# A change to a kernel

A Trainium2 kernel in raw Bass. Each change is traced through the code before it is run; then its result is given, and at the end why.

## The inputs

From the reference program:

~~~python
D_MODEL = 1024
BATCH = 1
SEQ = 512
DEPTH = 2
DEC_BATCH = 8
DEC_SEQ = 4
PAST_LEN = 4096
PAGE_SIZE = 128
N_EVEN = (DEPTH + 1) // 2
N_ODD = DEPTH // 2
N_VMIX = max(N_ODD - 1, 0)
MIX_A = D_MODEL // 2
H_A = 4
DV_A = MIX_A // H_A
DK_A = DV_A // 2
KA_DIM = H_A * DK_A
GK_RANK = 16
GK_NORM = 16.0
MIX_B = D_MODEL - MIX_A
H_B = 4
DV_B = MIX_B // H_B
N_B = 128
KB_DIM = H_B * N_B
SPLIT_SIZES = (KA_DIM, KA_DIM, MIX_A, MIX_A, GK_RANK, KB_DIM, KB_DIM, MIX_B, MIX_B)
IN_EVEN = sum(SPLIT_SIZES)
CHUNK = 64
LB_FLOOR = 1e-20
N_C = 64
H_C = D_MODEL // N_C
D_DECAY_LORA = 64
D_AAA_LORA = 64
D_MV_LORA = 32
D_GATE_LORA = 128
FFN_DIM = -(-8 * D_MODEL // (3 * 256)) * 256
PLE_DIM = 256
RMS_EPS = 1e-6
GN_EPS = 64e-5
kernel_name = 'gla_hgrn2_rwkv7_hybrid_step'
~~~

The reference program's inputs, by name, type and shape:

~~~text
x_prompt: float32 [1, 512, 1024]
x_sample: float32 [8, 4, 1024]
p_prompt: float32 [2, 1, 512, 256]
p_sample: float32 [2, 8, 4, 256]
state_gla: float32 [1, 8, 4, 64, 128]
state_hgrn: float32 [1, 8, 4, 128, 128]
state_rwkv: float32 [1, 8, 16, 64, 64]
state_shift: float32 [1, 8, 1024]
norm_mix: float32 [2, 1024]
norm_ffn: float32 [2, 1024]
norm_ple: float32 [2, 1024]
norm_final: float32 [1024]
w_in_even: float32 [1, 1024, 3600]
w_gk2: float32 [1, 16, 256]
b_gk: float32 [1, 256]
gla_norm: float32 [1, 128]
hgrn_gamma: float32 [1, 512]
hgrn_norm: float32 [1, 128]
w_out_even: float32 [1, 1024, 1024]
rw_mu: float32 [1, 6, 1024]
rw_wr: float32 [1, 1024, 1024]
rw_wk: float32 [1, 1024, 1024]
rw_wv: float32 [1, 1024, 1024]
rw_wo: float32 [1, 1024, 1024]
rw_w0: float32 [1, 1024]
rw_w1: float32 [1, 1024, 64]
rw_w2: float32 [1, 64, 1024]
rw_a0: float32 [1, 1024]
rw_a1: float32 [1, 1024, 64]
rw_a2: float32 [1, 64, 1024]
rw_v0: float32 [0, 1024]
rw_v1: float32 [0, 1024, 32]
rw_v2: float32 [0, 32, 1024]
rw_g1: float32 [1, 1024, 128]
rw_g2: float32 [1, 128, 1024]
rw_kk: float32 [1, 1024]
rw_ka: float32 [1, 1024]
rw_rk: float32 [1, 16, 64]
rw_lnw: float32 [1, 1024]
rw_lnb: float32 [1, 1024]
w_ffn_gate: float32 [2, 1024, 2816]
w_ffn_up: float32 [2, 1024, 2816]
w_ffn_down: float32 [2, 2816, 1024]
w_ple: float32 [2, 256, 1024]
w_ple_gate: float32 [2, 1024, 1024]
~~~

## The kernel

This version passes the check below. Parts that the changes do not touch are left out, as marked.

~~~python
from contextlib import ExitStack
import numpy as np
import concourse.bass as bass
from concourse import mybir
F32 = mybir.dt.float32
F32R = mybir.dt.float32r
ACT = mybir.ActivationFunctionType
ALU = mybir.AluOpType
ds = bass.ds
P = 128
D = 1024
KT = D // P
# ... lines 13 to 44 left out
    def at(self, step):
        if self.known is not None:
            return self.sem, self.known[self.name, step]
        return self.sem, 1
# ... lines 49 to 51 left out
VCOL = {}
# ... lines 53 to 64 left out
    return np.concatenate(masks + [scan_resets(CE), p // ST == np.arange(NB)[None, :]], 1).astype(np.float32)
def scan_resets(chunk):
    t = np.arange(T)
    keep = np.where(t < TP, t % chunk != 0, t % ST != 0)
    return np.broadcast_to(keep, (P, T))
def odd_tables():
    p, t = np.arange(P)[:, None], np.arange(CO)[None, :]
    s = p % CO
    same_head = p // NC == np.arange(P)[None, :] // NC
    halves = []
    for level in range(1, 6):
        m = 1 << (level - 1)
        halves.append((s // (2 * m) == t // (2 * m)) & (s % (2 * m) < m) & (t % (2 * m) >= m))
    prompt = [s < t, s <= t]
    sample = [(s < t) & (s // ST == t // ST), (s <= t) & (s // ST == t // ST)]
    head = [(2 * k + p // NC) == np.arange(HC)[None, :] for k in range(KT)]
    batch = [s // ST == np.arange(NB)[None, :]]
    return np.concatenate([scan_resets(CO), same_head] + halves + prompt + sample + head + batch, 1).astype(np.float32)
def head_spread():
    return (np.arange(HC)[:, None] == np.arange(D)[None, :] // NC).astype(np.float32)
TABC = 1104
def trunk(nc, a, o, known, seen, stop=99):
    ctx = ExitStack()
    with ctx:
        def sb(name, shape, dt=F32):
            return ctx.enter_context(nc.sbuf_tensor(name, shape, dt))
        def sem(name):
            return ctx.enter_context(nc.semaphore(name))
        class Section:
            def __init__(self, name):
                def signal(by):
                    return Signal(sem(f"{name}_{by}"), f"{name}_{by}", seen, known)
                self.pe, self.act, self.dve = signal("pe"), signal("act"), signal("dve")
                self.pool, self.dma = signal("pool"), signal("dma")
        hT = sb("hT", [P, KT, T])
        xs_byte = (nc.sbuf_base + 31) // 32 * 32
        xs = sb("x_split", [P, 2 * KT * T], F32R)
        xh = xs[:, 0:KT * T].rearrange("p (k t) -> p k t", k=KT)
        xl = xs[:, KT * T:2 * KT * T].rearrange("p (k t) -> p k t", k=KT)
# ... lines 104 to 114 stand in the diff
        mix = sb("mix", [P, MIXC])
        ps = ctx.enter_context(nc.psum_tensor("ps", [P, 8, 512], F32))
        def col(name, i=0):
            half, at, _ = VCOL[name]
            return vec[:, half, at + i:at + i + 1]
        raw_in = [sem("slabA_loaded"), sem("slabB_loaded")]
        head_ok = [sem("slabA_head"), sem("slabB_head")]
        rest_ok = [sem("slabA_rest"), sem("slabB_rest")]
        mm_ok = [sem("productA"), sem("productB")]
        bank_free = [sem("banksA_read"), sem("banksB_read")]
        x_free = sem("input_tile_read")
        def W(name, layer):
            return a[name][layer]
        w_in = W("w_in_even", 0)
        stages = {}
        order = []
        def stage(name, n, units):
            stages[name] = (n, units)
            order.append(name)
        X = (xh, xl)
        stage("v_a", 2, [(w_in, EVEN_IN["v_a"], 256, 0, KT, X), (w_in, EVEN_IN["v_a"] + 128, 256, 0, KT, X)])
        stage("i_b", 2, [(w_in, EVEN_IN["i_b"], 256, 0, KT, X), (w_in, EVEN_IN["i_b"] + 128, 256, 0, KT, X)])
        stage("gk", 1, [(w_in, EVEN_IN["gk"], 0, 0, KT, X)])
        for name, n in (("f_b", 2), ("k_a", 1), ("q_a", 1), ("q_b", 2), ("g_a", 2), ("g_b", 2)):
            stage(name, n, [(w_in, EVEN_IN[name], 256, 0, KT, X), (w_in, EVEN_IN[name] + 128, 256, 0, KT, X)])
        stage("w_out", 4, [(W("w_out_even", 0), 0, 256, 0, KT, X), (W("w_out_even", 0), 128, 256, 0, KT, X)])
        base = mix_byte
        hid = nc.alloc_sbuf_tensor_at("hidden_split", [P, 2, FT, T], F32R, offset=base)
        ple = nc.alloc_sbuf_tensor_at("ple_split", [P, 2, PLE // P, T], F32R, offset=base + 4 * 2 * FT * T)
        MIXF = 2 * FT * T + 2 * (PLE // P) * T
        PLEW = 17600
        plew = nc.alloc_sbuf_tensor_at("ple_weight_split", [P, 2, PLE // P, D], F32R, offset=base + 4 * PLEW)
        plew_raw = nc.alloc_sbuf_tensor_at("ple_weight_raw", [P, PLE // P, D], F32, offset=base + 4 * 24000)
        def tail_stages(i):
            for half in range(2):
                c = half * FT * P
                stage(f"up{i}{half}", FT, [(W("w_ffn_gate", i), c, 128, 0, KT, X), (W("w_ffn_up", i), c, 128, 0, KT, X)])
                stage(f"down{i}{half}", 4, [(W("w_ffn_down", i), 0, 256, c, FT, (hid[:, 0], hid[:, 1])),
                                            (W("w_ffn_down", i), 128, 256, c, FT, (hid[:, 0], hid[:, 1]))])
# ... lines 154 to 161 left out
        stage("rw_o", 4, [(W("rw_wo", 0), 0, 256, 0, KT, X), (W("rw_wo", 0), 128, 256, 0, KT, X)])
        tail_stages(1)
        used = {}
# ... lines 165 to 179 left out
        def sp_stage(sp, name):
            n, units = stages[name]
            def load(i):
                for s, (w, c, step, row, kt, _) in enumerate(units):
# ... lines 184 to 190 left out
                with sp.Fori(0, n) as i:
                    load(i)
            else:
                for i in range(n):
                    load(i)
        def act_head(act, name, s, i):
            use, kt = used[name][s] + i, stages[name][1][s][4]
            act.wait_ge(raw_in[s], 16 * use + 16)
            act.wait_ge(mm_ok[s], use)
            act.activation(wh[:, s, 0:kt * P], raw[:, s, 0:kt * P], ACT.Copy).then_inc(head_ok[s], 1)
        def dve_rest(dve, name, s, i):
            use, kt = used[name][s] + i, stages[name][1][s][4]
            dve.wait_ge(head_ok[s], use + 1)
            dve.tensor_tensor(wl[:, s, 0:kt * P], raw[:, s, 0:kt * P], wh[:, s, 0:kt * P].bitcast(F32),
                              ALU.subtract).then_inc(rest_ok[s], 1)
        def ahead(split, eng, name, s, i, last):
            if not last:
                split(eng, name, s, i + 1)
                return
            at = order.index(name) + 1
            while at < len(order) and len(stages[order[at]][1]) <= s:
                at += 1
            if at < len(order):
                split(eng, order[at], s, 0)
        def unit_products(pe, name, i, s, ready=None, freed=False):
            _, _, _, _, kt, (uh, ul) = stages[name][1][s]
            use = used[name][s] + i
            pe.wait_ge(head_ok[s], use + 1)
            pe.wait_ge(rest_ok[s], use + 1)
            pe.wait_ge(bank_free[s], use)
            for k in range(kt):
                if ready is not None:
                    ready(pe, k)
                for w, x, first in ((wh, uh, True), (wh, ul, False), (wl, uh, False)):
                    for h in range(2):
                        mm = pe.matmul(ps[:, 2 * s + h, 0:TH], w[:, s, k * P:(k + 1) * P],
                                       x[:, k, h * TH:(h + 1) * TH], start=first and k == 0,
                                       stop=k == kt - 1 and w is wl)
# ... lines 229 to 234 stand in the diff
                for s in range(len(units)):
                    unit_products(pe, name, i, s, freed=freed and last and s == len(units) - 1)
            first = 0
            if ready is not None:
                for s in range(len(units)):
                    unit_products(pe, name, 0, s, ready if s == 0 else None, freed and n == 1)
                first = 1
            each(pe, n, name, products, first)
        def out2(s):
            return ps[:, 2 * s:2 * s + 2, 0:TH]
        def two(ap):
            return ap.rearrange("p (h t) -> p h t", h=2)
        def cols(at, *shape):
            n = int(np.prod(shape))
            ap = mix[:, at:at + n]
            if len(shape) == 2:
                return ap.rearrange("p (a b) -> p a b", a=shape[0])
            if len(shape) == 3:
                return ap.rearrange("p (a b c) -> p a b c", a=shape[0], b=shape[1])
            return ap
        xtok = cols(0, 5, D)
        vrow = cols(5 * D, 2, P)
        vT = cols(0, KT, T)
        gate = cols(8 * T, KT, T)
        qq = cols(16 * T, KTILES, T)
        kk = cols(22 * T, KTILES, T)
        lg = cols(28 * T, KTILES, T)
        vtok = cols(34 * T, 5, D)
        ktok = cols(34 * T + 5 * D, 5, KTILES * P)
        soft = cols(34 * T + 5 * D, KTILES, T)
        pT = cols(34 * T + 5 * D + 5 * KTILES * P, 8, 5, CE)
        qk = cols(0, LEVELS, T)
        ee = cols(LEVELS * T, 2, T)
        oT = cols(22 * T, KT, T)
        sq = cols(34 * T, 2, T)
        rstd = cols(36 * T, 2, T)
        nrm = cols(38 * T, 2, T)
        lrT = cols(34 * T + 5 * D, T)
        wgk2 = cols(34 * T + 5 * D + 3300, HA * DKA)
        lbs = cols(34 * T + 5 * D + 5 * KTILES * P + 2500, 40)
        alias = nc.alloc_sbuf_tensor_at("even_scratch", [P, 8704], F32, offset=xs_byte)
# ... lines 276 to 434 left out
        E3 = Section("even_scores")
# ... lines 436 to 598 left out
        def pool_scores(pool):
            pool.wait_ge(*E2.dve.at(f"b{KTILES - 1}"))
            for n, (kt, level) in enumerate(steps):
# ... lines 602 to 604 left out
                if n >= 2:
                    pool.wait_ge(*E3.dve.at(f"qk{n - 2}"))
                pool.tensor_tensor(e[:, :, 0, :], mid, b[:, :, 0, :], ALU.subtract)
                pool.tensor_tensor(e[:, :, 1, :], b[:, :, 1, :], mid, ALU.subtract).then_inc(*E3.pool.done(f"e{n}"))
            for kt in range(KTILES):
                b, e = lg[:, kt, :], ee[:, kt % 2, :]
                if kt >= 2:
                    pool.wait_ge(*E3.dve.at(f"kh{kt - 2}"))
                else:
                    pool.wait_ge(*E3.dve.at(f"qk{len(steps) - 2 + kt}"))
# ... lines 615 to 618 left out
                ins.then_inc(*E3.pool.done(f"eh{kt}"))
        def dve_scores(dve):
            dve.wait_ge(mm_ok[0], used["w_out"][0])
            dve.wait_ge(mm_ok[1], used["w_out"][1])
            dve.wait_ge(*E2.dve.at(f"b{KTILES - 1}"))
            def factors(n):
                kt, level = steps[n]
                e, z = halves_of(ee[:, n % 2, :], level), halves_of(qk[:, level - 1, :], level)
                dve.wait_ge(*E3.act.at(f"e{n}"))
                if kt > 0:
                    dve.wait_ge(*E3.pe.at(f"g{heads_of[kt - 1][-1]}"))
                dve.tensor_tensor(z[:, :, 0, :], e[:, :, 0, :], halves_of(kk[:, kt, :], level)[:, :, 0, :], ALU.mult)
                dve.tensor_tensor(z[:, :, 1, :], e[:, :, 1, :], halves_of(qq[:, kt, :], level)[:, :, 1, :],
                                  ALU.mult).then_inc(*E3.dve.done(f"qk{n}"))
            def masked(j):
                h = jobs[j][1]
                b0 = 4 * (j % 2)
                dve.wait_ge(*E3.pe.at(f"g{h}"))
                if j > 0:
                    dve.wait_ge(*E3.dve.at(f"ps{jobs[j - 1][1]}"))
                for q in range(4):
# ... lines 640 to 643 left out
                    if q == 3:
                        dve.wait_ge(*E3.dve.at(f"a{h}_1"))
                    dve.tensor_tensor(out.rearrange("p (l c t) -> p l c t", l=nl, c=4),
                                      ps[:, b0 + q, 0:nl * 256].rearrange("p (l c t) -> p l c t", l=nl, c=4), m,
                                      ALU.mult).then_inc(*E3.dve.done(f"m{h}_{q}"))
                    if q > 0:
                        dve.wait_ge(*E3.dve.at(f"m{h}_{q}"))
                        if q > 1:
                            dve.wait_ge(*E3.dve.at(f"a{h}_{q - 1}"))
                        dve.tensor_tensor(mt[:, 0, 0:nl * 256], mt[:, 0, 0:nl * 256], out, ALU.add).then_inc(
                            *E3.dve.done(f"a{h}_{q}"))
                dve.wait_ge(*E3.dve.at(f"a{h}_3"))
                dve.tensor_tensor(pT[:, h, 0:4, :], mt[:, 0, 0:256].rearrange("p (c t) -> p c t", c=4),
                                  mt[:, 0, 256:512].rearrange("p (c t) -> p c t", c=4), ALU.add).then_inc(
                    *E3.dve.done(f"p{h}"))
                dve.tensor_tensor(mt[0:TS, 1, 0:96].rearrange("p (l t) -> p l t", l=3),
                                  ps[0:TS, b0 + 3, 256:352].rearrange("p (l t) -> p l t", l=3),
                                  lvmask[0:TS, 0:3, 0:TS], ALU.mult).then_inc(*E3.dve.done(f"s{h}"))
                dve.wait_ge(*E3.dve.at(f"s{h}"))
                dve.tensor_tensor(mt[0:TS, 1, 0:32], mt[0:TS, 1, 0:32], mt[0:TS, 1, 32:64], ALU.add).then_inc(
                    *E3.dve.done(f"s2{h}"))
                dve.wait_ge(*E3.dve.at(f"s2{h}"))
                dve.tensor_tensor(pT[0:TS, h, 4, 0:TS], mt[0:TS, 1, 0:32], mt[0:TS, 1, 64:96], ALU.add).then_inc(
                    *E3.dve.done(f"ps{h}"))
# ... lines 668 to 680 left out
            for kt in range(KTILES):
                b, e = lg[:, kt, :], ee[:, kt % 2, :]
                dve.wait_ge(*E3.act.at(f"eq{kt}"))
                dve.tensor_tensor(kk[:, kt, :], kk[:, kt, :], e, ALU.mult).then_inc(*E3.dve.done(f"kh{kt}"))
                dve.tensor_tensor(qq[:, kt, :], qq[:, kt, :], b, ALU.mult)
                dve.tensor_copy(ebl[:, kt, 0:NCE], b[:, 0:TP].rearrange("p (n c) -> p n c", c=CE)[:, :, CE - 1])
                dve.tensor_copy(ebl[:, kt, NCE:NCE + NB], b[:, TP:T].rearrange("p (n c) -> p n c", c=ST)[:, :, ST - 1]
                                ).then_inc(*E3.dve.done(f"qh{kt}"))
        def act_scores(act):
            for n in range(len(steps)):
                act.wait_ge(*E3.pool.at(f"e{n}"))
                w = span(steps[n][1])
                act.activation(ee[:, n % 2, 0:w], ee[:, n % 2, 0:w], ACT.Exp).then_inc(*E3.act.done(f"e{n}"))
            for kt in range(KTILES):
                act.wait_ge(*E3.pool.at(f"eh{kt}"))
                act.activation(ee[:, kt % 2, :], ee[:, kt % 2, :], ACT.Exp)
                act.activation(lg[:, kt, :], lg[:, kt, :], ACT.Exp).then_inc(*E3.act.done(f"eq{kt}"))
        def pe_scores(pe):
            for s in range(2):
                pe.wait_ge(bank_free[s], used["w_out"][s])
            pe.wait_ge(*E2.dve.at("qb"))
            pe.wait_ge(*E2.dve.at("kb3"))
            for j, (kt, h) in enumerate(jobs):
                _, r0, dk = rows(h)
                b0 = 4 * (j % 2)
                if j >= 2:
                    pe.wait_ge(*E3.dve.at(f"ps{jobs[j - 2][1]}"))
                for level in range(LEVELS + 1):
                    left = kk[r0:r0 + dk, kt, :] if level == 0 else qk[r0:r0 + dk, level - 1, :]
                    right = qq[r0:r0 + dk, kt, :] if level == 0 else left
                    if level:
                        pe.wait_ge(*E3.dve.at(f"qk{steps.index((kt, level))}"))
                    for c in range(NCE):
                        at = (level % 2) * 256 + (c // 2) * CE
                        mm = pe.matmul(ps[64 * (c % 2):64 * (c % 2) + CE, b0 + level // 2, at:at + CE],
                                       left[:, c * CE:(c + 1) * CE], right[:, c * CE:(c + 1) * CE],
                                       start=True, stop=True)
                    if level <= 2:
                        at = 256 + 32 * level
                        pe.matmul(ps[0:TS, b0 + 3, at:at + TS], left[:, TP:T], right[:, TP:T], start=True, stop=True)
                mm.then_inc(*E3.pe.done(f"g{h}"))
        gla_out, hgrn_out, out_sem = sem("gla_sample_out"), sem("hgrn_sample_out"), sem("outputs_out")
        prompt_out = sem("even_prompt_states_out")
        loads4 = [Signal(sem(f"even_states{i}"), f"even_states{i}", seen, known) for i in range(KTILES)]
# ... lines 725 to 735 stand in the diff
            pe.wait_ge(*E4.act.at(f"kt{KTILES - 1}"))
            pe.wait_ge(*E3.dve.at(f"qh{KTILES - 1}"))
            for c in range(NCE):
                b0 = 4 * (c % 2)
                r, tt = 64 * (c % 2), c // 2
                if c >= 2:
                    pe.wait_ge(*E4.act.at(f"o{c - 2}"))
                    pe.wait_ge(*E4.dve.at(f"s{c - 2}_{KTILES - 1}"))
                for h in range(8):
                    kt, r0, dk = rows(h)
                    mm = pe.matmul(ps[r0:r0 + dk, b0 + 1 + kt // 4, (kt % 4) * DV:(kt % 4 + 1) * DV],
                              ktok[r:r + CE, tt, kt * P + r0:kt * P + r0 + dk],
                              vtok[r:r + CE, tt, h * DV:(h + 1) * DV], start=True, stop=True)
                mm.then_inc(*E4.pe.done(f"s{c}"))
                for h in range(8):
                    mm = pe.matmul(ps[:, b0, h * CE:(h + 1) * CE], vtok[r:r + CE, tt, h * DV:(h + 1) * DV],
                                   pT[r:r + CE, h, tt, :], start=h == 0, stop=c == 0, skip_group_check=True)
                if c > 0:
                    even, odd = [0, 2], [1, 3]
                    for i, h in enumerate((even if r == 0 else odd) + [4, 5, 6, 7] + (odd if r == 0 else even)):
                        kt, r0, dk = rows(h)
                        pe.wait_ge(*E4.dve.at(f"s{c - 1}_{kt}"))
                        if i == 6:
                            pe.wait_ge(*E4.pe.at(f"rows{c}"))
                        mm = pe.matmul(ps[:, b0, h * CE:(h + 1) * CE], state[c % 2][r0:r0 + dk, kt, :],
                                       qq[r0:r0 + dk, kt, c * CE:(c + 1) * CE], start=False, stop=True,
                                       skip_group_check=True)
                        if i == 5:
                            mm.then_inc(*E4.pe.done(f"rows{c}"))
                mm.then_inc(*E4.pe.done(f"o{c}"))
            pe.wait_ge(*E4.act.at(f"o{NCE - 1}"))
            pe.wait_ge(*E4.dve.at(f"s{NCE - 1}_{KTILES - 1}"))
            for kt in range(KTILES):
                b0 = 4 * (kt % 2)
                pe.wait_ge(*loads4[kt].at(f"ss{kt}"))
                if kt >= 2:
                    pe.wait_ge(*E4.dve.at(f"ss{kt - 2}"))
                for h in heads_of[kt]:
                    _, r0, dk = rows(h)
                    pe.wait_ge(*E4.pool.at(f"vx{h}"))
                    for g in range(2):
                        mm = pe.matmul(ps[r0:r0 + dk, b0 + g, :], ktok[0:TS, 4, kt * P + r0:kt * P + r0 + dk],
# ... lines 778 to 780 left out
                for h in heads_of[kt]:
                    _, r0, dk = rows(h)
# ... lines 783 to 791 left out
        def act_chunks(act):
            for j in range(KTILES):
                b0 = 2 * (j % 4)
# ... lines 795 to 797 left out
                act.activation(ktok[:, 0:4, j * P:(j + 1) * P], ps[:, b0, :].rearrange("p (c k) -> p c k", c=4),
                               ACT.Copy)
                act.activation(ktok[0:TS, 4, j * P:(j + 1) * P], ps[0:TS, b0 + 1, 0:P], ACT.Copy).then_inc(
# ... lines 801 to 805 left out
            act.wait_ge(*E4.dve.at(f"s{NCE - 1}_{KTILES - 1}"))
# ... lines 807 to 815 left out
        def dve_chunks(dve):
            for c in range(NCE):
                b0 = 4 * (c % 2)
                for kt in range(KTILES):
                    src = ps[:, b0 + 1 + kt // 4, (kt % 4) * DV:(kt % 4 + 1) * DV]
                    dve.wait_ge(*E4.pe.at(f"s{c}"))
                    if c == 0:
                        dve.tensor_copy(state[1][:, kt, :], src).then_inc(*E4.dve.done(f"s{c}_{kt}"))
                        continue
                    dve.wait_ge(*E4.dve.at(f"s{c - 1}_{kt}"))
                    if c > 1:
                        dve.wait_ge(*E4.pe.at(f"o{c - 1}"))
                    dve.scalar_tensor_tensor(out=state[(c + 1) % 2][:, kt, :], in0=state[c % 2][:, kt, :], scalar=ebl[:, kt, c:c + 1],
                                             in1=src, op0=ALU.mult, op1=ALU.add).then_inc(*E4.dve.done(f"s{c}_{kt}"))
            for kt in range(KTILES):
                b0 = 4 * (kt % 2)
# ... lines 832 to 838 left out
                dve.tensor_tensor(new, new, ps[:, b0:b0 + 2, :], ALU.add).then_inc(*E4.dve.done(f"ss{kt}"))
        def pool_chunks(pool):
            pool.wait_ge(mm_ok[0], used["w_out"][0])
            pool.wait_ge(mm_ok[1], used["w_out"][1])
# ... lines 843 to 853 left out
            pool.wait_ge(*E3.dve.at(f"ps{HA + HB - 1}"))
            pool.wait_ge(*E3.dve.at(f"qh{KTILES - 1}"))
# ... lines 856 to 956 left out
        out_even = add_stage("w_out", gate_ready, norm_f0)
# ... lines 958 to 975 left out
        def tail_of(i):
# ... lines 977 to 989 left out
            def pe_in(pe):
                pe.wait_ge(*S.dma.at("p"))
                for tt in range(5):
                    n = P if tt < 4 else TS
                    bank = 4 + tt if tt < 2 else 6 + tt % 2
                    if tt == 4:
                        pe.wait_ge(*S.dve.at("t2"))
                    for k in range(2):
                        mm = pe.transpose(ps[:, bank, k * n:(k + 1) * n], ptok[0:n, tt, k * P:(k + 1) * P],
                                          ident[0:n, 0:n])
                    mm.then_inc(*S.pe.done(f"t{tt}"))
            def dve_in(dve):
                for tt in range(5):
                    n = P if tt < 4 else TS
                    bank = 4 + tt if tt < 2 else 6 + tt % 2
                    dve.wait_ge(*S.pe.at(f"t{tt}"))
                    dve.tensor_copy(pf[:, :, tt * P:tt * P + n],
                                    ps[:, bank, 0:2 * n].rearrange("p (k t) -> p k t", k=2)).then_inc(
# ... lines 1008 to 1011 left out
                dve.wait_ge(*S.act.at("wh"))
                dve.tensor_tensor(plew[:, 1, :, :], plew_raw[:, :, :], plew[:, 0, :, :].bitcast(F32), ALU.subtract).then_inc(
                    *S.dve.done("wl"))
            def act_split(act):
# ... lines 1016 to 1018 left out
                act.activation(plew[:, 0, :, :], plew_raw[:, :, :], ACT.Copy).then_inc(*S.act.done("wh"))
# ... lines 1020 to 1153 left out
        small = nc.alloc_sbuf_tensor_at("odd_small", [P, 8704], F32, offset=xs_byte)
# ... lines 1155 to 1158 left out
        quad = nc.alloc_sbuf_tensor_at("odd_quad", [P, 8704], F32, offset=xs_byte)
# ... lines 1160 to 1179 left out
        def act_mix2(act):
# ... lines 1181 to 1186 left out
            for i in range(KT):
                act.wait_ge(*O0.pe.at(f"w2{i}"))
                b0 = 2 * (i % 2)
                if i >= 2:
                    act.wait_ge(*O0.dve.at(f"a{i - 2}"))
                act.activation(two((t1, t2)[i % 2]), ps[:, b0:b0 + 2, 0:TH], ACT.Sigmoid, bias=col("rw_w0", i)).then_inc(
                    *O0.act.done(f"w{i}"))
                act.wait_ge(*O0.pe.at(f"a2{i}"))
                act.activation(two((e1, e2)[i % 2]), ps[:, 4 + b0:6 + b0, 0:TH], ACT.Sigmoid, bias=col("rw_a0", i)).then_inc(
# ... lines 1196 to 1237 left out
        def pe_mix(pe):
# ... lines 1239 to 1253 left out
            for i in range(KT):
                b0 = 2 * (i % 2)
                if i >= 2:
                    pe.wait_ge(*O0.act.at(f"a{i - 2}"))
                for w, x, b, name in ((w2, lw_, b0, "w2"), (a2, la_, 4 + b0, "a2")):
# ... lines 1259 to 1454 left out
        def spots(q):
            js, _, ncp, _ = quad_shape(q)
            return [(2 * par + g, cp, g, i) for cp in range(ncp) for i in range(KT) for par in range(min(2, len(js)))
                    for g in range(2)]
        def level_count(q):
            return 5 if q < QUADS else 2
        def blocks(ap, q):
            js, pr, ncp, _ = quad_shape(q)
            return ap[0:pr, 0:256 * ncp].rearrange("p (c t) -> p c t", t=CO)
        def at_block(ap, tile, cp, i):
            c = (cp * KT + i) * CO
            return ap[32 * tile:32 * tile + 32, c:c + CO]
        vus = [vu, mix[:, 21760:23808].rearrange("p (c g i v) -> p c g i v", c=2, g=2, i=KT)]
        scs = [sc, quad[:, 2048:4096].rearrange("p (c g i t) -> p c g i t", c=2, g=2, i=KT)]
        xTs = [xT, mix[:, 23808:24320]]
        kb_by_token = mix[:, 0:8704].rearrange("p (i n c) -> p i n c", i=KT, n=NCO)
        kb_sample = mix[:, 24320:25344].rearrange("p (i g c) -> p i g c", i=KT, g=2)
        read_by = {}
        def key_rows(q, cp, i, g):
            return kb_by_token[:, i, 4 * q + 2 * cp + g, :] if q < QUADS else kb_sample[:, i, g, :]
        def parts_of(q):
            ncp = quad_shape(q)[2]
            parts = [("sc", (cp, g), "dve") for cp in range(ncp) for g in range(2)]
            parts += [("vt", 0, "act"), ("vt", 1, "dve")]
            keys = [("kt", j, "act") for j in range(2 * ncp)]
            for level in range(2, level_count(q) + 1):
                parts.append(("P", level, "act"))
                parts += keys[0:1]
                parts.append(("X", level, "dve"))
                parts += keys[1:2]
                keys = keys[2:]
            if q >= 3:
                parts += [("st", b, "dve" if b % 2 else "act") for b in range(4 * q - 12, 4 * q - 8)]
            if q == QUADS:
                parts.append(("rts", 0, "dve"))
            return [(kind, x, by, k % 2) for k, (kind, x, by) in enumerate(parts)]
        def part_name(q, kind, x):
            return {"sc": lambda: f"sc{q}{x[0]}{x[1]}", "st": lambda: f"st{x}", "rts": lambda: "rts"}.get(
# ... lines 1493 to 1498 stand in the diff
                for s in range(2):
                    pe.wait_ge(bank_free[s], used["rw_o"][s])
                pe.wait_ge(*O1.dve.at("s16"))
            for kind, x, by, bank in parts_of(q):
                if bank in read_by:
                    pe.wait_ge(*read_by[bank]())
# ... lines 1505 to 1513 stand in the diff
                elif kind == "vt":
                    for i in range(4):
                        mm = pe.transpose(out[0:nt, i * P:(i + 1) * P], vF[:, 4 * x + i, q * P:q * P + nt], ident[:, :])
                elif kind == "kt":
                    n = 4 * q + 2 * (x // 2)
                    for i in range(4):
# ... lines 1520 to 1530 stand in the diff
                                       at_block(xTs[q % 2], tile, cp, i), start=True, stop=True)
                elif kind == "st":
                    r = slice(64 * (x % 2), 64 * (x % 2) + 64)
                    pe.wait_ge(slot_in[x % 2], 16 * (x // 2 + 1))
                    for i in range(KT):
                        mm = pe.transpose(out[:, i * NC:(i + 1) * NC], lio[r, i * P:(i + 1) * P], ident[r, r])
                else:
                    pe.wait_ge(*O2.act.at("st6"))
                    pe.wait_ge(*O2.dve.at("st7"))
                    for b in range(NB):
                        for i in range(KT):
                            for g in range(2):
                                r = slice(64 * g, 64 * g + 64)
                                o2 = out[r, i * 64:(i + 1) * 64].rearrange("p (s t) -> p s t", s=2)
                                mm = pe.matmul(o2[:, :, b * ST:(b + 1) * ST], hs[r, i, b, :],
                                               qr[r, i, NCO - 1, :, b * ST:(b + 1) * ST], start=True, stop=True)
                mm.then_inc(*O2.pe.done(part_name(q, kind, x)))
                read_by[bank] = lambda by=by, q=q, kind=kind, x=x: taken(by, q, kind, x)
                yield
        def act_prepare(act, q):
            js, pr, ncp, nt = quad_shape(q)
            for kind, x, by, bank in parts_of(q):
                if by == "act":
                    name = part_name(q, kind, x)
                    act.wait_ge(*O2.pe.at(name))
                    if kind == "vt":
                        for j in js:
                            act.activation(
                                vus[q % 2][64 * (j % 2):64 * (j % 2) + 32, j // 2, :, 0:4, :].rearrange("p g i v -> p i g v"),
                                ps[32 * j:32 * j + 32, bank, :].rearrange("p (i g v) -> p i g v", i=4, g=2),
                                ACT.Copy).then_inc(*O2.act.done(name if j == js[-1] else f"vt{q}_{j}"))
                    elif kind == "kt":
                        half = slice(4 * (x % 2), 4 * (x % 2) + 4)
                        n = 4 * q + 2 * (x // 2)
                        dst = kb_by_token[0:pr, half, n:n + 2, :] if q < QUADS else kb_sample[0:pr, half, :, :]
                        act.activation(dst, ps[0:pr, bank, :].rearrange("p (i g c) -> p i g c", i=4, g=2),
                                       ACT.Copy).then_inc(*O2.act.done(name))
                    elif kind == "P":
                        act.activation(pp[0:pr, 0:256 * ncp], ps[0:pr, bank, 0:256 * ncp], ACT.Copy).then_inc(
                            *O2.act.done(name))
                    else:
                        act.activation(hs[:, :, x, :], ps[:, bank, :].rearrange("p (i v) -> p i v", i=KT),
                                       ACT.Copy).then_inc(*O2.act.done(name))
                yield
        def dve_prepare(dve, q):
            js, pr, ncp, nt = quad_shape(q)
# ... lines 1577 to 1580 left out
            if q == 0:
                for k in range(4):
                    r = slice(32 * k, 32 * k + 32)
# ... lines 1584 to 1586 left out
            for kind, x, by, bank in parts_of(q):
                if by == "dve":
                    name = part_name(q, kind, x)
                    dve.wait_ge(*O2.pe.at(name))
                    if kind == "sc":
                        dve.tensor_tensor(scs[q % 2][0:pr, x[0], x[1], :, :],
                                          ps[0:pr, bank, :].rearrange("p (i t) -> p i t", i=KT),
                                          scm[0:pr, q // QUADS, :].unsqueeze(1).to_broadcast([pr, KT, 64]),
                                          ALU.mult).then_inc(*O2.dve.done(name))
                        if x == (ncp - 1, 1):
                            dve.wait_ge(*O2.dve.at(name))
                            for par in range(min(2, len(js))):
                                for g in range(2):
                                    k = 2 * par + g
                                    mm = dve.tensor_copy(
                                        aT[32 * k:32 * k + 32, 0:256 * ncp].rearrange("p (c i t) -> p c i t", c=ncp, i=KT),
                                        scs[q % 2][64 * par + 32:64 * par + 64, 0:ncp, g, :, 0:CO])
                            mm.then_inc(*O2.dve.done(f"aT{q}"))
                            dve.wait_ge(*O2.dve.at(f"aT{q}"))
                            dve.tensor_tensor(blocks(bT, q), blocks(aT, q), halving(1), ALU.mult).then_inc(
                                *O2.dve.done(f"b{q}1"))
                            dve.wait_ge(*O2.dve.at(f"b{q}1"))
                            dve.tensor_tensor(blocks(xTq, q), id32[0:pr].unsqueeze(1).to_broadcast([pr, nb, CO]),
                                              blocks(bT, q), ALU.subtract).then_inc(*O2.dve.done(f"X{q}1"))
                            next_level(dve, q, 2)
                    elif kind == "vt":
                        for j in js:
                            dve.tensor_copy(
                                vus[q % 2][64 * (j % 2):64 * (j % 2) + 32, j // 2, :, 4:8, :].rearrange("p g i v -> p i g v"),
                                ps[32 * j:32 * j + 32, bank, :].rearrange("p (i g v) -> p i g v", i=4, g=2)).then_inc(
                                *O2.dve.done(name if j == js[-1] else f"vt{q}_{j}"))
                    elif kind == "X":
                        dve.tensor_tensor(xTq[0:pr, 0:32 * nb], xTq[0:pr, 0:32 * nb], ps[0:pr, bank, 0:32 * nb],
                                          ALU.subtract).then_inc(*O2.dve.done(name))
                        if x < level_count(q):
                            next_level(dve, q, x + 1)
                    elif kind == "st":
                        dve.tensor_copy(hs[:, :, x, :], ps[:, bank, :].rearrange("p (i v) -> p i v", i=KT)).then_inc(
                            *O2.dve.done(name))
                    else:
                        dve.tensor_copy(rts, ps[:, bank, :].rearrange("p (i s t) -> p i s t", i=KT, s=2)).then_inc(
                            *O2.dve.done(name))
                yield
        def next_level(dve, q, level):
            _, pr, ncp, _ = quad_shape(q)
            dve.wait_ge(*O2.dve.at(f"X{q}{level - 1}"))
            dve.transpose(xx[0:pr, 0:256 * ncp], xTs[q % 2][0:pr, 0:256 * ncp])
            dve.tensor_tensor(blocks(bT, q), blocks(aT, q),
                              lvO[0:pr, level - 1, :].unsqueeze(1).to_broadcast([pr, 8 * ncp, CO]), ALU.mult).then_inc(
                *O2.dve.done(f"b{q}{level}"))
        def go_on(preparation, n):
            for _ in range(n):
                next(preparation, None)
        def pe_chunk(pe, q, j, preparation):
            n, cp, par = 4 * q + j, j // 2, j % 2
            vu, sc, xT = vus[q % 2], scs[q % 2], xTs[q % 2]
            if j == 0:
# ... lines 1644 to 1652 stand in the diff
            mm.then_inc(*O2.pe.done(f"av{n}" if n else "R0"))
# ... lines 1654 to 1678 stand in the diff
                for g in range(2):
                    rows_g = slice(rb + 32 * g, rb + 32 * g + 32)
# ... lines 1681 to 1687 stand in the diff
            if not sample:
                for i in range(KT):
                    for g in range(2):
                        mm = pe.matmul(ps[64 * g:64 * g + 64, 7, i * NC:(i + 1) * NC],
                                       key_rows(q, cp, i, g)[r], vu[r, cp, g, i, :], start=True, stop=True)
                mm.then_inc(*O2.pe.done(f"H{n}"))
            for i in range(KT):
                for g in range(2):
                    mm = pe.matmul(ps[64 * g:64 * g + 64, 6, i * CO:(i + 1) * CO], vu[r, cp, g, i, :],
# ... lines 1697 to 1702 stand in the diff
            for j in quad_shape(q)[0]:
                n, rb, cp = 4 * q + j, 64 * (j % 2), j // 2
                act.wait_ge(*O2.pe.at(f"R{n}"))
                act.activation(rb_[rb:rb + 32, 0, :, :], ps[rb:rb + 32, 2, :].rearrange("p (i v) -> p i v", i=KT),
                               ACT.Copy).then_inc(*O2.act.done(f"R{n}"))
                go_on(preparation, 2)
                act.wait_ge(*O2.pe.at(f"U{n}"))
                act.activation(vu[rb + 32:rb + 64, cp, 0, :, :],
                               ps[rb + 32:rb + 64, 4, :].rearrange("p (i v) -> p i v", i=KT), ACT.Copy,
                               scale=-1.0).then_inc(*O2.act.done(f"U{n}"))
                go_on(preparation, 1)
                act.wait_ge(*O2.pe.at(f"o{n}"))
                act.activation(qr[:, :, n, 0, :], ps[:, 6, 0:256].rearrange("p (i t) -> p i t", i=KT),
                               ACT.Copy).then_inc(*O2.act.done(f"o{n}"))
                go_on(preparation, 2)
        def dve_chunks_odd(dve, q, preparation):
            vu = vus[q % 2]
            for j in quad_shape(q)[0]:
                n, rb, cp = 4 * q + j, 64 * (j % 2), j // 2
                dve.wait_ge(*O2.pe.at(f"R{n}"))
                dve.tensor_copy(rb_[rb + 32:rb + 64, 1, :, :],
                                ps[rb + 32:rb + 64, 3, :].rearrange("p (i v) -> p i v", i=KT)).then_inc(
                    *O2.dve.done(f"R{n}"))
                go_on(preparation, 2)
                dve.wait_ge(*O2.pe.at(f"U{n}"))
                dve.tensor_scalar(vu[rb + 32:rb + 64, cp, 1, :, :],
                                  ps[rb + 32:rb + 64, 5, :].rearrange("p (i v) -> p i v", i=KT), -1.0, None,
                                  ALU.mult).then_inc(*O2.dve.done(f"U{n}"))
                go_on(preparation, 1)
                if q == QUADS:
                    continue
                dve.wait_ge(*O2.pe.at(f"H{n}"))
                total = ps[:, 7, :].rearrange("p (i v) -> p i v", i=KT)
                if n > 0:
                    dve.tensor_tensor(hst, hst, total, ALU.add).then_inc(*O2.dve.done(f"h{n}"))
                    dve.wait_ge(*O2.dve.at(f"h{n}"))
                    total = hst
                by4 = lambda ap: ap.rearrange("p (s i) v -> p s i v", s=2)
                dve.tensor_tensor(by4(hst), by4(total), wc[:, :, :, n:n + 1].to_broadcast([P, 2, 4, NC]), ALU.mult).then_inc(
# ... lines 1742 to 1750 left out
        def pe_new_states(pe):
            for k, (g, i) in enumerate(heads2):
                bank = i % 2
# ... lines 1754 to 1756 left out
                pe.matmul(ps[64 * g:64 * g + 64, bank, :], kb_sample[0:64, i, g, :],
                          vux2[k % 2], start=True, stop=True).then_inc(*O2.pe.done(f"ns{k}"))
            for b in range(NB + 1):
                b0 = 2 + 2 * (b % 2)
# ... lines 1761 to 1765 left out
                for i in range(KT):
                    src = hs[:, i, b, :] if b < NB else hst[:, i, :]
                    mm = pe.transpose(ps[0:64, b0 + i // 4, (i % 4) * P:(i % 4 + 1) * P], src, ident[:, :])
# ... lines 1769 to 1819 left out
        gate_w = nc.alloc_sbuf_tensor_at("gate_w_split", [P, 2, D], F32R, offset=mix_byte)
        spread_r = nc.alloc_sbuf_tensor_at("head_spread_r", [P, D], F32R, offset=mix_byte + 4 * 7488)
        gate_x = nc.alloc_sbuf_tensor_at("gate_x_split", [P, 4, T], F32R, offset=mix_byte + 4 * 23808)
# ... lines 1823 to 1855 left out
        def pe_ogate(pe):
# ... lines 1857 to 1874 left out
            for i in range(KT):
# ... lines 1876 to 1880 left out
                tile = slice(i * P, (i + 1) * P)
                for h in range(2):
                    half = slice(h * TH, (h + 1) * TH)
                    pe.matmul(ps[:, h, 0:TH], spread_r[0:HC, tile], s16h[:, half], start=True, stop=False)
                    pe.matmul(ps[:, h, 0:TH], spread_r[0:HC, tile], s16l[:, half], start=False, stop=True)
                for h in range(2):
                    half = slice(h * TH, (h + 1) * TH)
# ... lines 1888 to 1937 left out
        out_odd = add_stage("rw_o", o_ready, norm_f1)
# ... lines 1939 to 1975 left out
        ] + tail_parts[0] + [
            dict(sync=lambda e: [sp_stage(e, n) for n in order[order.index("rw_r"):order.index("rw_o") + 1]]),
        ] + odd_parts + odd_late + [
            dict(sync=lambda e: [sp_stage(e, n) for n in order[order.index("rw_o") + 1:]]),
# ... lines 1980 to 1983 left out
        with nc.Block() as block:
            @block.sync
            def _(sp):
# ... lines 1987 to 1990 left out
            def _(pe):
# ... lines 1992 to 1995 left out
            def _(act):
# ... lines 1997 to 2000 left out
            def _(dve):
# ... lines 2002 to 2005 left out
            def _(pool):
# ... lines 2007 to 2021 left out
def build(new_core, shapes, stop=99):
    known = None
    for _ in range(2):
# ... lines 2025 to 2030 left out
def kernel(**inputs):
# ... lines 2032 to 2038 left out
    return tuple(r.results[0][f"out_{n}"] for n, _ in _OUTS)
~~~

## The check

Each version is built for the chip and then run in the instruction-level simulator with its race detector on. The run must end, and the outputs must be finite and agree with the reference within bounds. A version can fail by a data race, a semaphore race, a deadlock, NaN or inf, wrong values, a read of memory that it has not written, or a refusal by the build. The simulator fills memory that was never written with NaN and refuses most reads of bytes that still belong to an earlier tile. The race detector takes semaphore waits and drains, with what follows from them, as order. Queue order serves between TensorE's matmuls and transposes, except in the row-tile case below; on another engine it does not order a compute instruction's write after an earlier compute instruction's read, whatever the distance. It also counts as data races, when nothing orders them, two engines on one PSUM bank and 32-partition quadrant, reads included; two matmuls from different row tiles of one tiling mode into one bank and quadrant; and two Pool instructions in which different Q7 cores both read or both write the same 16 partitions, the cores being counted from each operand's start partition. A wait on an engine's compute instruction covers its earlier compute instructions. Most reads of SBUF or PSUM bytes last written under another tensor's name are refused, padding included.

## Change 1, to the kernel above

~~~diff
--- before.py
+++ after.py
@@ -104,11 +104,13 @@
         raw = sb("w_raw", [P, 2, FT * P])
         wh = sb("w_head", [P, 2, FT * P], F32R)
         wl = sb("w_rest", [P, 2, FT * P], F32R)
+        ident_byte = (nc.sbuf_base + 31) // 32 * 32
         ident = sb("ident", [P, P])
         ones = sb("ones", [P, P])
         vec = sb("vectors", [P, 2, P])
         eps = sb("epsilons", [P, 3])
         eps_rms, eps_gn, bias17 = eps[:, 0:1], eps[:, 1:2], eps[:, 2:3]
+        tab_byte = (nc.sbuf_base + 31) // 32 * 32
         tab = sb("tables", [P, TABC])
         MIXC = 30016
         mix_byte = (nc.sbuf_base + 31) // 32 * 32
@@ -229,6 +231,11 @@
                 if freed and k < kt - 1:
                     mm.then_inc(x_free, 1)
             mm.then_inc(mm_ok[s], 1)
+        spare_w = nc.alloc_sbuf_tensor_at("spare_weights", [P, P], F32R, offset=ident_byte)
+        spare_x = nc.alloc_sbuf_tensor_at("spare_input", [P, 512], F32R, offset=tab_byte)
+        def spare_products(pe, bank, n):
+            for _ in range(n):
+                pe.matmul(ps[:, bank, :], spare_w[:, :], spare_x[:, :], start=True, stop=True)
         def pe_stage(pe, name, ready=None, freed=False):
             n, units = stages[name]
             def products(i, last):
@@ -725,11 +732,12 @@
         def pe_chunks(pe):
             for j in range(KTILES):
                 b0 = 2 * (j % 4)
-                pe.wait_ge(*E3.dve.at(f"kh{j}"))
                 if j < 4:
                     pe.wait_ge(*E3.dve.at(f"ps{HA + HB - 1}"))
                 else:
                     pe.wait_ge(*E4.act.at(f"kt{j - 4}"))
+                spare_products(pe, b0, 4)
+                pe.wait_ge(*E3.dve.at(f"kh{j}"))
                 for c in range(4):
                     pe.transpose(ps[:, b0, c * P:(c + 1) * P], kk[:, j, c * P:(c + 1) * P], ident[:, :])
                 pe.transpose(ps[0:TS, b0 + 1, 0:P], kk[:, j, TP:T], ident[:, :]).then_inc(*E4.pe.done(f"kt{j}"))
@@ -1493,6 +1501,7 @@
                 kind, lambda: f"{kind}{q}{x}")()
         def taken(by, q, kind, x):
             return (O2.act if by == "act" else O2.dve).at(part_name(q, kind, x))
+        spare = {"bank": 4}
         def pe_prepare(pe, q):
             js, pr, ncp, nt = quad_shape(q)
             if q == 0:
@@ -1505,9 +1514,9 @@
                 out = ps[:, bank, :]
                 if kind == "sc":
                     cp, g = x
-                    for par in range(min(2, len(js))):
-                        n = 4 * q + 2 * cp + par
-                        for i in range(KT):
+                    for i in range(KT):
+                        for par in range(min(2, len(js))):
+                            n = 4 * q + 2 * cp + par
                             mm = pe.matmul(out[64 * par:64 * par + 64, i * 64:(i + 1) * 64],
                                            kb[64 * g:64 * g + 64, i, n, :, :], qr[64 * g:64 * g + 64, i, n, :, :],
                                            start=True, stop=True)
@@ -1520,11 +1529,13 @@
                         mm = pe.transpose(out[0:pr, i * P:(i + 1) * P], kb[:, 4 * (x % 2) + i, n:n + (pr // 64), :, :],
                                           ident[:, :])
                 elif kind == "P":
+                    spare_products(pe, spare["bank"], 1 if q else 4)
                     pe.wait_ge(*O2.dve.at(f"b{q}{x}"))
                     for tile, cp, g, i in spots(q):
                         mm = pe.matmul(at_block(out, tile, cp, i), at_block(bT, tile, cp, i), at_block(xx, tile, cp, i),
                                        start=True, stop=True)
                 elif kind == "X":
+                    spare_products(pe, spare["bank"], 1 if q else 4)
                     pe.wait_ge(*O2.act.at(f"P{q}{x}"))
                     for tile, cp, g, i in spots(q):
                         mm = pe.matmul(at_block(out, tile, cp, i), at_block(pp, tile, cp, i),
@@ -1644,9 +1655,10 @@
                 pe.wait_ge(*O2.act.at(f"kt{q}{2 * quad_shape(q)[2] - 1}"))
                 pe.wait_ge(*O2.dve.at(f"X{q}{level_count(q)}"))
                 pe.wait_ge(*O2.dve.at(f"vt{q}1"))
+                spare_products(pe, 4, 16)
             rb, sample = 64 * par, q == QUADS
-            for g in range(2):
-                for i in range(KT):
+            for i in range(KT):
+                for g in range(2):
                     mm = pe.matmul(ps[rb + 32 * g:rb + 32 * g + 32, 2 + g, i * NC:(i + 1) * NC],
                                    sc[rb:rb + 32, cp, g, i, 0:CO], vu[rb:rb + 32, cp, g, i, :],
                                    start=i == 0, stop=False, skip_group_check=True)
@@ -1654,25 +1666,27 @@
             if sample:
                 pe.wait_ge(*O2.dve.at("rts"))
             if n > 0:
+                spare_products(pe, 4, 2)
                 pe.wait_ge(*O2.dve.at(f"H{n - 1}"))
                 pe.wait_ge(*O2.act.at(f"o{n - 1}"))
             if n > 0:
                 pe.wait_ge(*O2.pe.at(f"av{n}"))
-                for g in range(2):
-                    r = slice(64 * g, 64 * g + 64)
-                    for i in range(KT):
+                for i in range(KT):
+                    for g in range(2):
+                        r = slice(64 * g, 64 * g + 64)
                         w = rts[r, i, 0, :] if sample else qr[r, i, n, 0, :]
                         x = ident[r, r] if sample else hst[r, i, :]
                         mm = pe.matmul(ps[rb + 32 * g:rb + 32 * g + 32, 2 + g, i * NC:(i + 1) * NC], w, x, start=False,
                                        stop=True, skip_group_check=True)
                 mm.then_inc(*O2.pe.done(f"R{n}"))
-                for g in range(2):
-                    r = slice(64 * g, 64 * g + 64)
-                    for i in range(KT):
+                for i in range(KT):
+                    for g in range(2):
+                        r = slice(64 * g, 64 * g + 64)
                         w = ident[r, r] if sample else hst[r, i, :]
                         x = rts[r, i, 1, :] if sample else qr[r, i, n, 1, :]
                         pe.matmul(ps[r, 6, i * CO:(i + 1) * CO], w, x, start=i == 0, stop=False, skip_group_check=True)
             go_on(preparation, 2)
+            spare_products(pe, 4, 2)
             pe.wait_ge(*O2.act.at(f"R{n}"))
             pe.wait_ge(*O2.dve.at(f"R{n}"))
             for i in range(KT):
@@ -1681,7 +1695,9 @@
                     mm = pe.matmul(ps[rb + 32:rb + 64, 4 + g, i * NC:(i + 1) * NC], at_block(xT, 2 * par + g, cp, i),
                                    rb_[rows_g, g, i, :], start=True, stop=True)
             mm.then_inc(*O2.pe.done(f"U{n}"))
+            spare["bank"] = 7
             go_on(preparation, 1)
+            spare_products(pe, 7, 2)
             pe.wait_ge(*O2.act.at(f"U{n}"))
             pe.wait_ge(*O2.dve.at(f"U{n}"))
             r = slice(rb, rb + 64)
@@ -1697,6 +1713,7 @@
                                    sc[r, cp, g, i, CO:2 * CO], start=n == 0 and i == 0, stop=True,
                                    skip_group_check=True)
             mm.then_inc(*O2.pe.done(f"o{n}"))
+            spare["bank"] = 4
             go_on(preparation, 2)
         def act_chunks_odd(act, q, preparation):
             vu = vus[q % 2]
~~~

### Trace

1. The hunks, in the diff's order.
- Allocation: `ident_byte` and `tab_byte` record the aligned base just before `ident` and `tab` are allocated.
- Helpers: new names `spare_weights` [P, P] F32R at `ident_byte` and `spare_input` [P, 512] F32R at `tab_byte`. `spare_products` issues n matmuls into `ps[:, bank, :]`.
- `pe_chunks`: four spare products into bank b0 (0, 2, 4, 6, 0, 2). The wait on `kh{j}` moves behind them.
- Preparation: a dict `spare` holding 4 or 7. The `sc` loops swap to i outer, par inner. Spare products go ahead of the `P` and `X` waits.
- `pe_chunk`: 16 products into bank 4 at a quad's start; R, state and output loops become i outer, g inner; two products at each of three waits, in bank 4, 4, then 7; `spare["bank"]` switches to 7 after U and back to 4 after o.

2. Addresses and shapes. `ident` holds 128 fp32 per partition, 512 bytes; `spare_weights` covers 512 bytes. `tab` holds 1104 fp32; `spare_input` covers the first 512, or 2048 bytes. The output `ps[:, bank, :]` is 512 fp32, exactly one 2 KiB bank, and the moving operand has 512 columns, within the limit. Does the recorded byte equal the tensor's own start? `mix_byte` uses the same expression ahead of `sb("mix", ...)`, and `hid` is placed by it, so the intent is the exact start. No new space is consumed, as both names overlay existing tensors.

3. Operand legality. Stationary [128, 128] and moving [128, 512] are both F32R in SBUF and the output is fp32 in PSUM. The shapes are legal. Whether the builder demands a rounded F32R producer cannot be settled from the printed lines, and the Trainium skill does not say. The verdict must not rest on it.

4. Who writes the bytes of `spare_weights` and `spare_input` under those names? The two names appear in the diff only in `alloc_sbuf_tensor_at` and as operands of `pe.matmul(ps[:, bank, :], spare_w[:, :], spare_x[:, :], ...)`. Both names are new, so no left-out line of the earlier version can write through them, and no hunk adds a DMA, copy or memset. The identity is used under `ident` (`ident[:, :]` in the transposes), and the tables under `tab`. Those bytes are therefore last written under other names, or not written at all.

5. Could the overlay be accepted because the bytes are finite and nothing uses the product? The check states that most reads of bytes last written under another tensor's name are refused. It makes no exception for a discarded result. A matmul reads its full stationary and moving operands, so discarding the product does not avoid the reads. The other overlays shown fit this rule: `plew` is written by `act.activation(plew[:, 0, :, :], plew_raw...)` and by the DVE subtract into `plew[:, 1, :, :]`; `wl` is a true tensor written by `dve_rest`, and `wh[...].bitcast(F32)` keeps the name `w_head`. The new overlays have no such writer. The suspicion stands.

6. When is it first reached? In `pe_chunks`, j = 0: b0 = 0; PE waits for `ps{HA + HB - 1}` = `ps7`, then runs `spare_products(pe, 0, 4)`. The waits ahead are satisfied by DVE work that no changed line delays: `ps7` follows the score matmuls, which are unmodified. So PE reaches this first spare matmul, which reads `spare_weights`. The read happens on every schedule.

7. Bank conflicts at that site. Does DVE still read banks 0 to 7? `ps7` is the last masked job's final step, and the masked jobs run in order, so its wait covers all score reads. For j = 4, bank 0 was read by ACT copy `kt0`, and `pe.wait_ge(*E4.act.at(f"kt{j - 4}"))` precedes the products. This closes. The moved `kh{j}` wait still stands before the first transpose of `kk[:, j, ...]`, so the data is ordered.

8. The reordered loops. R for n > 0 alternates g: row tile 64*g writes bank 2 + g, so the two row tiles never share a bank. Bank 6 is `ps[r, 6, ...]`, with disjoint quadrants 0-1 and 2-3 for the two g. In bank 6 each g keeps `start=i == 0`; i = 0 still comes first for each g, and the zero region is per bank and quadrant, as the Trainium skill's PSUM page states. The `sc` swap alternates output partitions 64*par inside one contraction row tile 64*g. The first R loop reads `sc[rb:rb + 32]`, one row tile, into banks 2 and 3. All close, including the `mm` that carries each increment: it is issued last, and matmuls complete in program order on PE.

9. Spare banks in `pe_chunk`, middle trip n = 5. Bank 4 was read by ACT for U4; PE waited `O2.act.at("U4")` before o4, so the bank 4 products that follow are ordered. U5 then overwrites with `start=True`. After U5, ACT and DVE read banks 4 and 5, while `spare["bank"] = 7` moves the preparation's products away. Bank 7's last reader is DVE's H4, covered by `pe.wait_ge(*O2.dve.at(f"H{n - 1}"))`. H5's matmuls write bank 7 later, with `start=True`, in PE order. After o5 the bank returns to 4, and U5's readers have been waited for. In the first chunk n = 0, bank 7 has only earlier phases' users, whose left-out readers cannot be checked. Open groups in banks 2, 3 and 6 are untouched by clears in banks 4 and 7.

10. Later writes to `tab`, such as a load of the odd tables, would be writes after these reads; those lines are left out. This would be a second fault at most, met after step 6.

11. Weighing. Loop orders and bank choices hold where printed. The one certain fault is the operand naming: `spare_w` and `spare_x` have no writer under their names, and the first even-chunk spare product reads them on every schedule. A build objection to the F32R operands is possible but unsupported. The forecast is a refused read of memory belonging to another tensor.

Verdict before the run: it reads memory that it has not written, or goes out of bounds (chance of passing: 8 in 100).

### Result

The version read memory that it had not written, or went out of bounds.

~~~text
RuntimeError: Attempt to read data for sbuf tensor spare_weights_53 (id: 21) accessed memory that's potentially conflicting with
  - ident (line 90, 
~~~

## Trying a fix

Steps 4 to 6: `spare_weights_53` (id 21) is the unwritten overlay, and `ident` (line 90, message cut there) owns its bytes. `spare_input` over `tab` repeats the slip. These matmul operands need their writer's name; `ident` serves both roles, since `tab` likely gets reloaded between phases.

~~~diff
--- before.py
+++ after.py
@@ -105,5 +105,4 @@
         wh = sb("w_head", [P, 2, FT * P], F32R)
         wl = sb("w_rest", [P, 2, FT * P], F32R)
-        ident_byte = (nc.sbuf_base + 31) // 32 * 32
         ident = sb("ident", [P, P])
         ones = sb("ones", [P, P])
@@ -111,5 +110,4 @@
         eps = sb("epsilons", [P, 3])
         eps_rms, eps_gn, bias17 = eps[:, 0:1], eps[:, 1:2], eps[:, 2:3]
-        tab_byte = (nc.sbuf_base + 31) // 32 * 32
         tab = sb("tables", [P, TABC])
         MIXC = 30016
@@ -232,9 +230,7 @@
                     mm.then_inc(x_free, 1)
             mm.then_inc(mm_ok[s], 1)
-        spare_w = nc.alloc_sbuf_tensor_at("spare_weights", [P, P], F32R, offset=ident_byte)
-        spare_x = nc.alloc_sbuf_tensor_at("spare_input", [P, 512], F32R, offset=tab_byte)
         def spare_products(pe, bank, n):
             for _ in range(n):
-                pe.matmul(ps[:, bank, :], spare_w[:, :], spare_x[:, :], start=True, stop=True)
+                pe.matmul(ps[:, bank, 0:P], ident[:, :], ident[:, :], start=True, stop=True)
         def pe_stage(pe, name, ready=None, freed=False):
             n, units = stages[name]
~~~

Both operands now carry the name `ident`, which the existing transposes read in full, so the refused read is gone, and no reload of `tab` can race. Each product covers 128 columns instead of 512; its count and bank stay. The remaining risk is a fault hidden so far: a spare product in bank 4 or 7 against a left-out reader, or the detector's treatment of a full-array product before a smaller row tile. The printed waits speak against both. Chance of passing: 80 in 100.

The patched version passed the check.

The pass bears out mending both overlays together; neither was tried alone. The patch cures the fault and gives up 384 columns per product and the F32R operands. That `tab` is reloaded was a guess at left-out lines. "The printed waits speak against both" is too wide: readers in left-out lines, such as an earlier phase's reader of bank 7 at n = 0, cannot be checked. The waits on `R{n}` also do not cover the two bank 4 products before U, which are issued after the matmuls of `R{n}`, so only queue order stands between those products and the U matmuls. It was not run on a chip.

## Why change 1 failed

The stated check decides: most reads of bytes last written under another tensor's name are refused, and a discarded product is no exception. Before the change the identity was read by its own name, as `ident[:, :]`, so no read of it crossed names.

On a chip the overlay would only read other bytes: a later `start=True` matmul overwrites each spare product, and by the PSUM page `first_mm` overwrites old data. Only the checker objects (not run on a chip).

The trace in hindsight. The forecast was right; steps 4 to 6 decided it. Step 9 has one false phrase: "Bank 7's last reader is DVE's H4". For n = 4 the code sets `total = hst` after `h4`, so `h4` is the reader of bank 7 and H4 reads `hst`; the wait on H4 still covers it, because H4 comes after the wait for `h4`. Step 7's order of the masked jobs is printed, since `masked(j)` waits for `ps{jobs[j - 1][1]}`; that head 7 is the last job rests on the left-out `jobs` list. Step 3's doubt about F32R is settled only so far as the build let the failing version reach the simulator; the patched version multiplies `ident` as F32. Step 10's possible second fault rested on left-out lines, was never reached, and cannot arise in the patched version, whose spare products do not read `tab`.

To carry over. When a change reads bytes through a new name laid over an existing tensor, even for a result that is discarded, check that the bytes were last written under that name, and that the write is ordered before the read.
